# A change to a kernel

A Trainium2 kernel in raw Bass. Each change is traced through the code before it is run; then its result is given, and at the end why.

## The inputs

From the reference program:

~~~python
D_MODEL = 1024
BATCH = 1
SEQ = 512
DEPTH = 2
MLA_HEADS = 8
QK_NOPE_DIM = 64
QK_ROPE_DIM = 32
V_HEAD_DIM = 64
Q_LORA_RANK = 384
KV_LORA_RANK = 256
ROPE_THETA = 10000.0
Q_BLOCK = 128
MLA_WIDTH = MLA_HEADS * V_HEAD_DIM
POOL_WINDOWS = (2, 4, 8, 16)
POOL_GROUP_DIM = 64
POOL_WIDTH = len(POOL_WINDOWS) * POOL_GROUP_DIM
SG_HEADS = 4
SG_HEAD_DIM = 64
SG_WIDTH = SG_HEADS * SG_HEAD_DIM
SG_CHUNK = 128
D_MIX = MLA_WIDTH + POOL_WIDTH + SG_WIDTH
IN_COLS = Q_LORA_RANK + KV_LORA_RANK + QK_ROPE_DIM + POOL_WIDTH + 2 * SG_WIDTH
D_FF = -(-(8 * D_MODEL) // (3 * 256)) * 256
EPS = 1e-6
GRID_W = 64
CTX_LEN = 256
N_EVEN = (DEPTH + 1) // 2
N_ODD = DEPTH // 2
H_A = 4
DK_A = 128
DV_A = 128
H_B = 4
DK_B = 64
DV_B = 128
CONV_W = 3
CHUNK = 32
MIX_W = H_A * DV_A + H_B * DV_B
N_HEADS_C = 8
N_KV_C = 2
GROUP_C = N_HEADS_C // N_KV_C
HEAD_DIM = 128
AXIS_DIM = HEAD_DIM // 2
D_QKV_C = (N_HEADS_C + 2 * N_KV_C) * HEAD_DIM
D_FF_2 = ((8 * D_MODEL // 3 + 255) // 256) * 256
def setup_inputs(seed=0):
    out = dict(first_inputs(seed))
    for name, value in second_inputs(seed + 1).items():
        if name != "x":
            out[name + "_2"] = value
    return out
def setup_inputs(seed=0):
    import zlib
    import numpy as np
    out = dict(_drawn_inputs(seed))
    spreads = {}
    factors = {'q_norm': 8.0,
     'kv_norm': 6.834,
     'norm_g_2': 2.742,
     'hgrn_lb_2': 4.798,
     'ab_out_g_2': 8.0,
     'attn_qk_g_2': 8.0}
    for name, (base, spread) in spreads.items():
        noise = np.random.default_rng([zlib.crc32(name.encode()), seed]).standard_normal(out[name].shape)
        drawn = base * np.exp(spread * noise) if base else spread * noise
        out[name] = __import__('jax').numpy.asarray(drawn.astype(out[name].dtype))
    for name, factor in factors.items():
        out[name] = (out[name] * factor).astype(out[name].dtype)
    return out
~~~

## The kernel

This version passes the check below. Parts that the changes do not touch are left out, as marked.

~~~python
from contextlib import ExitStack, contextmanager
import numpy as np
import concourse.bass as bass
from concourse import mybir
F32 = mybir.dt.float32
F32R = mybir.dt.float32r
I32 = mybir.dt.int32
ALU = mybir.AluOpType
ACT = mybir.ActivationFunctionType
AX = mybir.AxisListType
P = 128
PICKED = 12
SIDE = 16
SHIFT = 0
T = 512
TC = 256
D = 1024
KD = D // P
# ... lines 19 to 26 left out
FT = F // P
QUARTERS = (6, 6, 6, 4)
SLOT = 2048
# ... lines 30 to 37 left out
    def did(self, engine, *names):
        self.n[engine] = self.n.get(engine, 0) + 1
        self.also(engine, *names)
        return 1
    def also(self, engine, *names):
        where = self.loop.get(engine)
        for name in names:
            self.marks[engine, name] = (self.n[engine], where[0] if where else None)
    def at(self, engine, name, i=None):
        marks, bodies = self.known
        if not marks:
            return 1
        n, loop = marks[engine, name]
        if loop is None:
            return n
        body, times = bodies[engine, loop]
        return n + (times - 1 if i is None else i) * body
# ... lines 55 to 69 left out
    def turns(self, engine, handle, name, times, done=0):
# ... lines 71 to 91 left out
    col = np.zeros((P, 4))
# ... lines 93 to 128 left out
    at, parts = {}, []
    for name, a in cols.items():
        a = np.ascontiguousarray(a, np.float32)
        at[name] = (sum(x.shape[1] for x in parts), a.shape[1])
        parts.append(a)
    return np.concatenate(parts, axis=1), at
def build(nc, a, out, scratch, known):
    tally = Tally(known)
    did, at, now = tally.did, tally.at, tally.now
    ctx = ExitStack()
    with ctx:
# ... lines 140 to 157 left out
        xT = keep("xT", [P, KD, T])
        hH, hL = keep("hH", [P, KD, T], F32R), keep("hL", [P, KD, T], F32R)
        raw = [keep(f"raw{s}", [P, SLOT]) for s in range(2)]
        WH0 = keep("WH0", [P, SLOT + SIDE], F32R)
        ncol, eps = keep("ncol", [P, 40]), keep("eps", [P, 1])
# ... lines 163 to 172 left out
        ht = keep("ht", [P, 2, T])
        rstd = keep("rstd", [P, T])
        ident, ones = keep("ident", [P, P]), keep("ones", [P, P])
# ... lines 176 to 195 left out
        vtok, _ = lay(end, ("vtok", [P, 4, NH * VD], F32))
        pm, pt0, send = lay(vend, ("pm", [P, 4, T], F32), ("pt0", [P, 4, T], F32))
        pt1, _ = lay(latents, ("pt1", [P, 4, T], F32))
        pt2, _ = lay(latents + size([P, 3, T]) * 2, ("pt2", [P, 4, T], F32))
        pt = (pt0, pt1, pt2)
        prow, vstage = lay(vend, ("prow", [P, 2, T + 2 * PAD], F32))
        pw, pd, vr, _ = lay(vstage, ("pw", [P, 2, T + 2 * PAD], F32), ("pd", [P, 2, T], F32), ("vr", [P, 16], F32))
        vsq, _ = lay(vstage, ("vsq", [P, 4 * SGW], F32))
        qT, kend = lay(send, ("qT", [P, NH, T], F32))
        kT, end1 = lay(kend, ("kT", [P, NH, T], F32))
        posi, posf, posn, _ = lay(send, ("posi", [P, T], I32), ("posf", [P, T], F32), ("posn", [P, T], F32))
        smx, _ = lay(end1, ("smx", [P, 4, 4], F32))
        FH, FL, silu, _ = lay(stage, ("FH", [P, QUARTERS[0], T], F32R), ("FL", [P, QUARTERS[0], T], F32R), ("silu", [P, 2, T], F32))
        w_s, w_sT, w_p, sgrow, _ = lay(stage + 76 * 1024, ("w_s", [P, 4, P], F32), ("w_sT", [P, 4, P], F32),
                                       ("w_p", [P, 2, P], F32), ("sgrow", [P, SGW], F32))
# ... lines 211 to 215 left out
        place_r, _ = lay(lasting2 - size([P, P]) - size([P, 8, P]), ("place_r", [P, 8, P], F32R))
        silu1, _ = lay(arena, ("silu1", [P, 2, T], F32))
        FH1, FL1, ctxend = lay(lasting2, ("FH1", [P, QUARTERS[0], T], F32R), ("FL1", [P, QUARTERS[0], T], F32R))
        cH, cL, ctxT1, _ = lay(lasting2, ("cH", [P, KD, TC], F32R), ("cL", [P, KD, TC], F32R), ("ctxT1", [P, KD, TC], F32))
        ctxin2, _ = lay(lasting2, ("ctxin2", [P, 2, D], F32))
        ctxin, _ = lay(stage + 76 * 1024, ("ctxin", [P, 2, D], F32))
# ... lines 222 to 271 left out
        class ContextPass:
            def __init__(self):
# ... lines 274 to 283 left out
                part = ctxend + 3 * size([P, HA, N])
# ... lines 285 to 304 left out
        PT_ = Latent()
        PC = ContextPass()
        gained, _ = lay(ctxend + 24 * 1024, ("gained", [P, 4, T], F32))
        ctxT, _ = lay(PT_.part, ("ctxT", [P, KD, TC], F32))
        ra_wk, rb_em, _ = lay(arena, ("ra_wk", [P, T], F32), ("rb_em", [P, T], F32))
# ... lines 310 to 314 left out
        FRESH_ROWS = {"t": 0, "m": KD}
# ... lines 316 to 320 left out
        j_y, j_tail = lay(j_end, ("j_y", [P, KD, T], F32))
        j_qH, _ = lay(j_end, ("j_qH", [P, NH, T], F32R))
        j_kH, c_kH, _ = lay(j_tail, ("j_kH", [P, 2, T], F32R), ("c_kH", [P, 2, TC], F32R))
        c_kL, _ = lay(arena, ("c_kL", [P, 2, TC], F32R))
        j_kL, _ = lay(lasting, ("j_kL", [P, 2, T], F32R))
        j_qL, _ = lay(lasting + size([P, 2, T]) + size([P, 4, 2 * P]), ("j_qL", [P, NH, T], F32R))
        five_rows = {"t": lay(PT_.five_at, ("t_five", [P, 5, T], F32))[0],
                     "m": lay(j_tail + size([P, 2, T]) + size([P, 2, TC]), ("m_five", [P, 5, T], F32))[0]}
        in_parts = lambda g: (j_qH[:, g, :], j_qL[:, g, :]) if g < NH else (j_kH[:, g - NH, :], j_kL[:, g - NH, :])
        PM = Pass("m", T, lasting + SHIFT)
        xin, _ = lay(latents, ("xin", [P, 4, D], F32))
        xtok, _ = lay(lasting + 28 * 1024 + SHIFT, ("xtok", [P, 4, D], F32))
        gdiag, _ = lay(arena, ("gdiag", [P, KD, P], F32))
        G = [ctx.enter_context(nc.psum_tensor(f"G{i}", [P, 512], F32)) for i in range(4)]
# ... lines 335 to 341 stand in the diff
        head_rows, _ = lay(j_tail + size([P, 2, T]) + size([P, 2, TC]), ("head_rows", [P, 2 * P], F32))
        SCORES = (*S, *M)
        RUNNING = {"t.y1": M[1], "m.y1": M[1]}
# ... lines 345 to 351 left out
        pe_done, act_done, dve_done = sem("pe_done"), sem("act_done"), sem("dve_done")
        raw_loaded = [[sem(f"raw_loaded{b}_{part}") for part in range(2)] for b in range(2)]
        weights_hi, weights_lo = sem("weights_hi"), sem("weights_lo")
# ... lines 355 to 360 left out
        x_added = sem("x_added")
# ... lines 362 to 367 left out
        first, size_of = {}, []
# ... lines 369 to 381 left out
        CHUNKS = len(size_of)
# ... lines 383 to 391 left out
        def parts(c):
            return (slice(0, cut_of[c]), slice(cut_of[c], size_of[c]))
# ... lines 394 to 407 left out
        def high(c):
            return WH[c % 2][:, SIDE:SIDE + SLOT] if c in beside else WH[c % 2][:, 0:SLOT]
        def low(c):
            return WL[c % 2][:, SIDE:SIDE + SLOT] if c in beside else WL[c % 2][:, 0:SLOT]
# ... lines 412 to 419 left out
        def shift(p, part):
            _, l, v = passes[p]
            return lambda k: mod[:, l, part * KD + k, v:v + 1]
# ... lines 423 to 431 left out
        def _(sp):
            def load(c, pieces):
                assert len(pieces) == sum(pieces_of[c])
                n = pieces_of[c][0]
                for part, some in enumerate((pieces[:n], pieces[n:])):
                    if c >= 2:
                        sp.wait_ge(weights_lo, 2 * (c - 2) + (1 if part == 0 and cut_of[c] <= cut_of[c - 2] else 2))
                    for dst, src in some:
                        sp.dma_start(dst, src).then_inc(raw_loaded[c % 2][part], 16)
            def columns(c, w, c0, cols=2 * P):
                view = slot(c, KD, cols)(raw)
                src = w[:, bass.ds(c0, cols)].rearrange("(k p) m -> p k m", p=P)
                return [(view[:, 2 * q:2 * q + 2, :], src[:, 2 * q:2 * q + 2, :]) for q in range(4)]
            def modulation(c):
                if c not in half_of:
                    return
                h = half_of[c]
                l, block, _, weights, _ = piece(h // 2)
                if c == first["t.gu0"]:
                    sp.wait_ge(x_added, FRESH_ROWS["t"] + KD)
                if h >= 2:
                    sp.wait_ge(dve_done, at("dve", f"ada.{h - 2}"))
                rows = a["ada_w_2"][l][KD // 2 * P * (h % 2):KD // 2 * P * (h % 2 + 1), block * 4 * P:block * 4 * P + 4 * P]
                sp.dma_start(weights[h % 2][:, :, :], rows.rearrange("(k p) m -> p k m", p=P)).then_inc(ada_loaded[h % 2], 16)
# ... lines 456 to 459 left out
            def feed_forward(n, w_g, g0, w_u, u0, w_d):
                for q, count in enumerate(QUARTERS):
                    for j in range(count):
                        t = first_tile[q] + j
                        c = first[f"{n}.gu{q}"] + j
                        view = raw[c % 2][:, :].rearrange("p (t k m) -> p t k m", t=2, k=KD)
                        pieces = []
                        for s, (w, at0) in enumerate(((w_g, g0), (w_u, u0))):
                            src = w[:, at0 + t * P:at0 + t * P + P].rearrange("(k p) m -> p k m", p=P)
                            pieces += [(view[:, s, 4 * i:4 * i + 4, :], src[:, 4 * i:4 * i + 4, :]) for i in range(2)]
                        load(c, pieces)
                        modulation(c - 1)
                    for c in range(first[f"{n}.dn{q}"], first[f"{n}.dn{q}"] + (4 if count == 6 else 2)):
                        cols = size_of[c] // count
                        o = (c - first[f"{n}.dn{q}"]) * cols
                        view = slot(c, count, cols)(raw)
                        src = w_d[first_tile[q] * P:first_tile[q + 1] * P, o:o + cols].rearrange("(k p) m -> p k m", p=P)
                        cuts = [count * i // 4 for i in range(5)]
                        load(c, [(view[:, cuts[i]:cuts[i + 1], :], src[:, cuts[i]:cuts[i + 1], :]) for i in range(4)])
                        modulation(c - 1)
            def column(dst, src, loaded=consts_loaded):
                sp.dma_start(dst, src, allow_slow_non_contiguous=True).then_inc(loaded, 16)
# ... lines 482 to 509 left out
            def first_block_weights(l):
# ... lines 511 to 516 left out
                view = raw[(c + 2) % 2][:, :].rearrange("p (t k m) -> p t k m", t=2, k=KD)
# ... lines 518 to 526 left out
                for n in range(2):
                    c = first[f"b{l}.uq"] + n
                    view = raw[c % 2][:, 0:1536].rearrange("p (k h m) -> p k h m", k=3, h=4)
# ... lines 530 to 533 left out
                view = raw[c % 2][:, :].rearrange("p (t k h m) -> p t k h m", t=2, k=2, h=NH)
# ... lines 535 to 541 left out
            def column_weights(p):
# ... lines 543 to 546 left out
                view = slot(c + 12, KD, P)(raw)
# ... lines 548 to 579 left out
        def _(pool):
# ... lines 581 to 584 left out
            def sides(l):
# ... lines 586 to 599 left out
                    pool.dma_start(w_p[r:r + 64, g // 2, r:r + 64], a["w_pool"][l, g]).then_inc(sides_loaded, 16)
                pool.dma_start(w_s[:, :, :], a["w_s"][l].rearrange("g p q -> p g q")).then_inc(sides_loaded, 16)
# ... lines 602 to 613 stand in the diff
            pool.dma_start(posi[:, :], a["positions"][0:1, :].broadcast_to([P, T])).then_inc(turns_loaded, 16)
            for dst, name in ((g_q, "q_norm"), (g_kv, "kv_norm")):
                for l in range(DEPTH):
                    pool.dma_start(dst[:, l, :], a[name][l].rearrange("(k p) -> p k", p=P), allow_slow_non_contiguous=True).then_inc(turns_loaded, 16)
            cut = first["b0.gu3"]
            low_parts(0, cut)
            sides(1)
            cut1 = first["b1.o"] + 2
            low_parts(cut, cut1)
            pool.wait_ge(pe_done, at("pe", "b1.att.scores"))
            pool.dma_start(ctxin[:, :, :], a["ctx_2"][0].rearrange("(t p) d -> p t d", p=P)).then_inc(ctx_loaded, 16)
            pool.wait_ge(pe_done, at("pe", f"b1.pv{NH // 2 - 1}"))
# ... lines 626 to 631 left out
            low_parts(cut1, cut2)
            pool.wait_ge(pe_done, at("pe", "b1.dn.last"))
            pool.dma_start(ctxin2[:, :, :], a["ctx_2"][0].rearrange("(t p) d -> p t d", p=P)).then_inc(ctx_loaded, 16)
            cut3 = first["m.qkv"] + 2
            def fresh_rows(n):
                for k in range(KD):
                    pool.wait_ge(dve_done, at("dve", f"{n}.d1.{k}"))
# ... lines 639 to 654 stand in the diff
        @block.scalar
        def _(act):
# ... lines 657 to 659 left out
            def hi(c):
                if c >= CHUNKS:
                    return
                assert c == hi_made[0], (c, hi_made)
                hi_made[0] += 1
                if c >= 2:
                    act.wait_ge(pe_done, at("pe", f"used.{c - 2}"))
                for part, cut in enumerate(parts(c)):
                    act.wait_ge(raw_loaded[c % 2][part], come(c, part))
                    nc.scalar.activation(high(c)[:, cut], raw[c % 2][:, cut], ACT.Copy).then_inc(weights_hi, 1)
# ... lines 670 to 719 left out
            def rounded(n, K, H, free, cols=T, shift=None, k0=0, temp=ht, late=None, late_at=None, then=None):
                for k in range(k0, K):
                    if k == (late_at or (0 if n in IN_BANKS and n != "b0.n1" else 2)) and late is not None:
                        hi(late)
                    act.wait_ge(dve_done, at("dve", f"{n}.h{k}"))
                    if k == 0:
                        act.wait_ge(pe_done, at("pe", free)) if free else None
                    if shift:
                        nc.scalar.activation(H[:, k, 0:cols], scaled_rows(n, temp, k, cols), ACT.Identity, bias=shift(k)).then_inc(act_done, did("act", f"{n}.H{k}"))
                    else:
                        nc.scalar.activation(H[:, k, 0:cols], scaled_rows(n, temp, k, cols), ACT.Copy).then_inc(act_done, did("act", f"{n}.H{k}"))
                    if then and k >= 2:
                        then(k - 2)
                if then:
                    then(K - 2)
                    then(K - 1)
# ... lines 736 to 1224 left out
            def high_head(k):
# ... lines 1226 to 1228 left out
                gate = PT_.ga[:, k, :] if k < HA else PT_.gb[:, k - HA, :]
# ... lines 1230 to 1266 left out
            def key_values():
                for k in range(6):
                    ended_square(k)
                yield
                for k in range(6, KD):
                    ended_square(k)
                stats_before[0] = "c.y2.sum"
                yield
                root("c.y2", TC // P, D)
                for _ in range(first_unit[3] - 2):
                    yield
                for k in range(KD):
                    added_square("k.n1", k, ctxT[:, k, :], lambda k: act.wait_ge(dve_done, at("dve", f"c.x2.{KD - 1}")))
                stats_before[0] = "k.n1.sum"
                yield
                root("k.n1", TC // P, D)
                yield
                rounded("k.n1", KD, PC.kH, None, TC, shift("k", 0), temp=sq)
# ... lines 1285 to 1292 left out
            def projected(n, y, N, K, after=()):
                c = first[f"{n}.o"]
                for k in range(K):
                    act.wait_ge(pe_done, at("pe", f"{n}.o{k}"))
                    nc.scalar.activation(y[:, k, :], out_bank(n, k)[:, 0:N], ACT.Copy).then_inc(act_done, did("act", f"{n}.y{k}"))
                    if n != "c":
# ... lines 1299 to 1301 left out
                        if k >= 3:
                            act.wait_ge(dve_done, at("dve", f"{n}.y1.cad{k - 2}"))
                        nc.scalar.activation(five_rows[n][:, k % 2, :] if k else S[0][:, :], y[:, k, :], ACT.Square, scale=mcols[:, passes[n][0], 1, k:k + 1])\
                            .then_inc(act_done, did("act", f"{n}.y1.c{k}"))
                    if k % 2 and k < KD - 1:
                        hi(c + 2 + k // 2)
                    for at_k, then in after:
                        if at_k == k:
                            then()
            def ended(n, y, N, which):
                if which == 1:
                    stats(f"{n}.y1", KD, None, None, N, k0=KD)
                else:
# ... lines 1315 to 1326 stand in the diff
            projected("c", PC.y, TC, KD, ((3, final_roots), (5, lambda: turned_context(2))))
            rounded("t.n1", KD, hH, f"c.o{KD - 1}", T, shift("t", 0), late=first["t.ab"] + 1, late_at=2)
            turned_context(3)
            act.dma_start(scratch[0], xT[:, :, :].rearrange("p k t -> p (k t)")).then_inc(x_out, 16)
            latent_columns()
            recurrence = latent_recurrence()
            next(recurrence)
            context_feed_forward(recurrence)
            rows_back()
# ... lines 1336 to 1342 stand in the diff
            nc.scalar.activation(sq[:, 0, :], kc[:, :, :].rearrange("p g t -> p (g t)"), ACT.Square).then_inc(act_done, did("act", "k.nk.sq"))
            stats_before[0] = "k.nk.sum"
            c = first["m.qkv"]
            turned = lambda g: j_qc[:, g, :] if g < NH else j_kl[:, g - NH, :]
            def head(j):
# ... lines 1348 to 1351 left out
                nc.scalar.activation(turned(g), G[j % 4][:, :], ACT.Copy).then_inc(act_done, did("act", f"m.h{g}"))
# ... lines 1353 to 1395 left out
            for s in range(4 * NH + 4):
# ... lines 1397 to 1400 left out
                if 3 <= s <= 4 * NH + 2:
# ... lines 1402 to 1405 left out
                    nc.scalar.activation(j_ptj[:, q % 2, 0:T], G[2 * (q % 2)][:, :], ACT.Copy).then_inc(act_done, did("act", f"m.pt{q}"))
                if s < 4 * NH:
                    act.wait_ge(dve_done, at("dve", f"m.nm{s}"))
                    if s >= 4:
                        act.wait_ge(pe_done, at("pe", f"m.pt{s - 4}"))
                    nc.scalar.activation(j_pm[:, s % 4, :], JOINT[s % 2][:, :], ACT.Exp, bias=jcol[:, s % 4, 3:4], scale=J_SCALE,
# ... lines 1412 to 1418 stand in the diff
            def here():
# ... lines 1420 to 1448 left out
            def norming(n, K, src, gain, H, L, cols=T, shift=None, temp=ht):
                def rest(k):
                    dve.wait_ge(act_done, at("act", f"{n}.H{k}"))
                    if shift:
                        V.scalar_tensor_tensor(L[:, k, 0:cols], scaled_rows(n, temp, k, cols), shift(k), H[:, k, 0:cols].bitcast(F32), ALU.add, ALU.subtract)\
                            .then_inc(dve_done, did("dve", f"{n}.L{k}"))
                    else:
                        V.tensor_tensor(L[:, k, 0:cols], scaled_rows(n, temp, k, cols), H[:, k, 0:cols].bitcast(F32), ALU.subtract)\
                            .then_inc(dve_done, did("dve", f"{n}.L{k}"))
# ... lines 1458 to 1473 left out
            def modulation(c):
                if c not in half_of:
                    return
                h = half_of[c]
                if h % 2 == 0 and h >= 4:
                    dve.wait_ge(pe_done, at("pe", f"ada.sum{h // 2 - 2}"))
                l, block, vs, weights, sums = piece(h // 2)
                b = h // 2 % 2
                dve.wait_ge(ada_loaded[h % 2], 16 * (h // 2 + 1))
                dve.wait_ge(dve_done, here())
                for k in range(KD // 2):
                    for i, v in enumerate(vs):
                        col = cvec[:, KD // 2 * (h % 2) + k, v:v + 1]
                        if k:
                            dve.wait_ge(dve_done, here() - (len(vs) - 1))
                        if k == 0 and h % 2 == 0:
                            V.tensor_scalar(sums[:, b, i, :], weights[h % 2][:, k, :], col, None, ALU.mult).then_inc(dve_done, did("dve", f"ada.{h}"))
                        else:
                            V.scalar_tensor_tensor(sums[:, b, i, :], weights[h % 2][:, k, :], col, sums[:, b, i, :], ALU.mult, ALU.add)\
                                .then_inc(dve_done, did("dve", f"ada.{h}"))
# ... lines 1494 to 1496 left out
            def modulated(p):
# ... lines 1498 to 1501 left out
                bias = ada_b[:, l, :].rearrange("p (b h c) -> p c h b", h=2, c=2)
# ... lines 1503 to 1507 left out
            def feed_forward(n, total, N=T, FH=FH, FL=FL, silu=silu, fresh=False, between=iter(()), last=None):
                for q, count in enumerate(QUARTERS):
                    for j in range(count):
# ... lines 1511 to 1514 left out
                        up = G[2 * (t % 2) + 1][:, 0:N]
# ... lines 1516 to 1790 left out
            def context_recurrence():
# ... lines 1792 to 1994 left out
                def rest(k):
                    dve.wait_ge(act_done, at("act", f"c.m.H{k}"))
                    own(V.tensor_tensor(hL[:, k, 0:N], ht[:, k % 2, 0:N], hH[:, k, 0:N].bitcast(F32), ALU.subtract), f"m.L{k}")
# ... lines 1998 to 2057 left out
            def fresh_sums(n, x):
                product = five_rows[n][:, 4, :]
                for k in range(KD):
# ... lines 2061 to 2065 left out
                    V.scalar_tensor_tensor(product if k else M[0][:, :], x[:, k, :], gain(n, 1)(k), out_bank(n, k)[:, :], ALU.mult, ALU.mult)\
                        .then_inc(dve_done, did("dve", f"{n}.y1.b{k}"))
                    if inner:
                        dve.wait_ge(act_done, at("act", f"{n}.y1.sq{k}"))
                        V.tensor_tensor(M[1][:, :] if k < KD - 2 else rstd[:, :], M[1][:, :], sq[:, k % 2, :], ALU.add).then_inc(dve_done, did("dve", f"{n}.y1.ad{k}"))
                        dve.wait_ge(dve_done, here())
                        V.tensor_tensor(M[0][:, :] if k < KD - 2 else five_rows[n][:, 3, :], M[0][:, :], product, ALU.add).then_inc(dve_done, did("dve", f"{n}.y1.bad{k}"))
                        dve.wait_ge(act_done, at("act", f"{n}.y1.c{k}"))
                        V.tensor_tensor(S[0][:, :] if k < KD - 2 else five_rows[n][:, 2, :], S[0][:, :], five_rows[n][:, k % 2, :], ALU.add).then_inc(dve_done, did("dve", f"{n}.y1.cad{k}"))
            def fresh_normed(n, y, x):
                r, crossed, gained_sums, both = ncol[:, 0:4], S[1][:, 0:4], S[1][:, 4:8], ncol[:, 4:8]
                gy, gx, sh = gain(n, 1), gain(n, 2), shift(n, 3)
                def update(k):
# ... lines 2079 to 2085 stand in the diff
                dve.wait_ge(dve_done, here())
                V.tensor_tensor(both, gained_sums, r, ALU.mult).then_inc(dve_done, did("dve", f"{n}.n2.cr"))
                dve.wait_ge(dve_done, here())
                V.scalar_tensor_tensor(both, crossed, 2.0, both, ALU.mult, ALU.add).then_inc(dve_done, did("dve", f"{n}.n2.b"))
                dve.wait_ge(dve_done, here())
                V.tensor_tensor(both, both, r, ALU.mult).then_inc(dve_done, did("dve", f"{n}.n2.br"))
                dve.wait_ge(dve_done, here())
                V.tensor_tensor(both, both, squared_x[:, int(n == "m"), :], ALU.add).then_inc(dve_done, did("dve", f"{n}.n2.abr"))
                dve.wait_ge(dve_done, here())
                V.tensor_scalar(squared_x[:, int(n == "m"), :], both, 0.0, None, ALU.max).then_inc(dve_done, did("dve", f"{n}.n2.var"))
                dve.wait_ge(pe_done, at("pe", f"{n}.y1.bc"))
                update(0)
                dve.wait_ge(act_done, at("act", f"{n}.n2.root"))
                V.reciprocal(ncol[:, 8:12], ncol[:, 12:16]).then_inc(dve_done, did("dve", f"{n}.n2.rec"))
                update(1)
# ... lines 2101 to 2114 stand in the diff
                fresh_normed(n, y1, x)
                feed_forward(n, ps.y2, N, ps.FH, ps.FL, ps.silu, fresh=True, between=between, last=f"{n}.y2")
                if n == "m":
                    added_sums("m.y2")
                    roots("m.y2")
                    for t in range(4):
                        for half in range(2):
                            dve.wait_ge(pe_done, at("pe", f"out.{t}{half}"))
                            dve.wait_ge(dve_done, here())
                            o = xtok[:, t, half * 512:half * 512 + 512]
                            V.scalar_tensor_tensor(o, OUT[t][half][:, :], ncol[:, t:t + 1], o, ALU.mult, ALU.add).then_inc(dve_done, did("dve", f"out.{t}{half}"))
                else:
                    added(n, 2, ps.y2, x, gain(p, 3), N)
# ... lines 2128 to 2203 left out
            def context_feed_forward(between):
                ps, total = PC, PC.y2
                for q, count in enumerate(QUARTERS):
                    for j in range(count):
# ... lines 2208 to 2210 left out
                        up, gate = bank[:, TC:2 * TC], ps.silu[:, t % 2, :]
# ... lines 2212 to 2430 left out
            def key_values():
                for k in range(1, 5):
                    ended_sum(k)
                yield
                for k in range(5, KD):
                    ended_sum(k)
                yield
                roots("c.y2", TC)
                yield
                dve.wait_ge(pe_done, at("pe", "c.y2.bc"))
                for half in range(2):
                    add_to("c", 2, PC.y2, ctxT, gain("c", 3), TC, 4 * half, 4 * half + 4, sq, S[0])
                    yield
                for _ in range(first_unit[3] - 5):
                    yield
                columns("k", (0,))
                added_sums("k.n1", TC)
                yield
                roots("k.n1", TC)
                yield
                dve.wait_ge(pe_done, at("pe", "k.n1.bc"))
                normed("k.n1", KD, lambda k: ctxT[:, k, :], gain("k", 0), PC.kH, PC.kL, TC, shift("k", 0), sq)
# ... lines 2453 to 2488 left out
            def head_low(g):
                high, low = in_parts(g)
# ... lines 2491 to 2515 left out
            for s in range(4 * NH + 4):
# ... lines 2517 to 2524 left out
                if s < 4 * NH:
                    dve.wait_ge(pe_done, at("pe", f"m.sc{s}"))
                    dve.wait_ge(dve_done, here())
                    col = jcol[:, s % 4, :]
# ... lines 2529 to 2531 left out
                if 1 <= s <= 4 * NH:
                    q = s - 1
                    col = jcol[:, q % 4, :]
# ... lines 2535 to 2546 left out
        def _(pe):
# ... lines 2548 to 2554 left out
            def streamed(c, groups, joint=False):
                pe.wait_ge(weights_hi, 2 * c + 2)
                for i, (dst, K, view, X, mark) in enumerate(groups):
                    for k in range(K):
                        xh, xl = X(k)
                        mm(dst, view(high(c), k), xh, start=(k == 0 and not (joint and i)), stop=False)
                        mm(dst, view(high(c), k), xl, start=False, stop=False)
                pe.wait_ge(weights_lo, 2 * c + 2)
                for i, (dst, K, view, X, mark) in enumerate(groups):
                    for k in range(K):
# ... lines 2565 to 2572 stand in the diff
                    for i, (dst, left, right, mark) in enumerate(groups):
                        (lh, ll), (rh, rl) = left(k), right(k)
                        for j, (x, y) in enumerate(((lh, rh), (lh, rl), (ll, rh))):
# ... lines 2576 to 2583 stand in the diff
                if n == "t.m" and k == HEAD_ORDER[1]:
                    turned_head(HA - 1)
                pe.wait_ge(act_done, at("act", f"{n}.H{k}"))
                pe.wait_ge(dve_done, at("dve", f"{n}.L{k}"))
            def weights_of(c, view):
                return lambda k: (view(high(c), k), view(low(c), k))
            def features(H, L, cols=T):
                return lambda k: (H[:, k, 0:cols], L[:, k, 0:cols])
            def chunk(c):
                pe.wait_ge(weights_lo, 2 * c + 2)
            stats_before = [None]
            AWAKE = {"b0.n1", "b0.n2", "b1.n1", "t.y1", "t.n2", "t.y2", "m.n1", "m.y1", "m.n2", "m.y2"}
            def keep_busy(n, times):
                if n in AWAKE:
                    if n == "t.n1":
                        pe.wait_ge(act_done, at("act", "ctx.7"))
                    for _ in range(times):
                        mm(S[0][:, 0:P], ident[:, :], ident[:, :], start=True, stop=True)
# ... lines 2602 to 2638 left out
            def turned_residual(k):
                pe.wait_ge(x_added, FRESH_ROWS["m"] + k + 1)
# ... lines 2641 to 2647 stand in the diff
                if stats_before[0]:
                    pe.wait_ge(dve_done, at("dve", stats_before[0]))
                if n in ADDED:
                    added_columns(n, K, cols)
                elif n in ROWS:
                    for k in range(K):
                        row_sums(n, k)
                        keep_busy(n, 1)
                    row_columns(n)
                else:
                    column_sums(n, K, cols, M[0], 0, lambda k: f"{n}.sq{k}")
                    tally.also("pe", f"{n}.sum")
                stats_before[0] = f"{n}.rec"
            def spread_roots(n, cols=T):
                keep_busy(n, 2)
                pe.wait_ge(dve_done, at("dve", f"{n}.rec"))
# ... lines 2664 to 2670 stand in the diff
                spread_roots(n, cols)
            def blocks(cols):
                return lambda b: (lambda w, k: w[:, 0:KD * cols].rearrange("p (k m) -> p k m", k=KD)[:, k, b * P:b * P + P])
            def sums_after(c):
                if c in half_of and half_of[c] % 2 and half_of[c] >= 3:
                    sums(half_of[c] // 2 - 1)
            summed = [0]
            def sums(p):
# ... lines 2679 to 2681 left out
                l, block, vs, _, part = piece(p)
                pe.wait_ge(dve_done, at("dve", f"ada.{2 * p + 1}"))
                chosen = pick[:, PICKED - 1 - block:PICKED + 31 - block]
                for v in vs:
                    same = [i for i, m in enumerate(modulations) if m[0] == l and v in m[2]]
                    for h in range(2):
                        r = 64 * v + 32 * h
                        last = mm(M[1][r:r + 32, 0:2 * P], chosen, part[:, p % 2, v, h * 2 * P:h * 2 * P + 2 * P], start=(p == same[0]), stop=(p == same[-1]))
                last.then_inc(pe_done, did("pe", f"ada.sum{p}"))
            def turned_sums(p):
                pe.wait_ge(dve_done, at("dve", f"ada.rows{p}"))
                for c in range(2):
                    last = nc.tensor.transpose(S[1][:, c * P:c * P + P], acc[:, 0, 0, c * P:c * P + P], ident[:, :])
                last.then_inc(pe_done, did("pe", f"ada.turned{p}"))
            def feed_forward(n, N=T, FH=FH, FL=FL, freed=(), between=iter(())):
# ... lines 2697 to 2702 stand in the diff
                            pe.wait_ge({"act": act_done, "dve": dve_done}[engine], at(engine, name))
                for q, count in enumerate(QUARTERS):
                    for j in range(count):
# ... lines 2706 to 2718 stand in the diff
                        sums_after(c)
                        next(between, None)
                    cols = size_of[first[f"{n}.dn{q}"]] // count
                    for k in range(0, KD, 2):
# ... lines 2723 to 2725 left out
                        b0 = (2 * (FT % 2) + k) % 4 if count == 4 else k % 4
                        lowered(c, [(G[b0 + s][:, 0:N], cols, o + s * P, f"{n}.dn{q}.{k + s}") for s in range(2)], count,
# ... lines 2728 to 2746 left out
            def lowered(c, outs, count, X, lows, joint=False):
                part = lambda w, k, cols, o: w[:, k * cols + o:k * cols + o + P]
                pe.wait_ge(weights_hi, 2 * c + 2)
                for ks in (range(count - 2), range(count - 2, count - 1), range(count - 1, count)):
                    if lows and ks[0] >= count - 2:
                        pe.wait_ge(dve_done, at("dve", lows[ks[0] - count]))
                    for i, (dst, cols, o, mark) in enumerate(outs):
                        for k in ks:
                            xh, xl = X(k)
# ... lines 2756 to 2765 left out
            def first_mixing(l):
# ... lines 2767 to 2772 left out
                X = features(hH, hL)
# ... lines 2774 to 3367 left out
            def key_values():
                for _ in range(2):
                    yield
                ended_columns()
                yield
                pe.wait_ge(dve_done, at("dve", "c.y2.rec"))
                to_all(S[0][:, 0:TC], 0).then_inc(pe_done, did("pe", "c.y2.bc"))
                for _ in range(first_unit[3] - 2):
                    yield
                feature_sums("k.n1", KD, TC)
                yield
                spread_roots("k.n1", TC)
                yield
# ... lines 3381 to 3444 left out
            def last_out(n, c):
                k, view = KD - 1, blocks(2 * P)(1)
                for q in range(KD):
                    for j, (x, y) in enumerate(((WH, hH), (WH, hL), (WL, hH))):
                        last = mm(out_bank(n, k)[:, :], view(x[c % 2], q), y[:, q, :], start=(q == 0 and j == 0), stop=(q == KD - 1 and j == 2))
                    if q == KD - 2:
                        if stats_before[0]:
                            pe.wait_ge(dve_done, at("dve", stats_before[0]))
                        pe.wait_ge(dve_done, at("dve", f"{n}.y1.cad{KD - 2}"))
# ... lines 3454 to 3457 left out
            def fresh_columns(n):
                keep_busy(f"{n}.y1", 4)
                pe.wait_ge(act_done, at("act", f"{n}.y1.sq{KD - 1}"))
                column_of(M[0], 0, sq[:, (KD - 1) % 2, :], False, True).then_inc(pe_done, did("pe", f"{n}.y1.sum"))
                pe.wait_ge(dve_done, at("dve", f"{n}.y1.b{KD - 1}"))
                column_of(S[1], 0, five_rows[n][:, 4, :], False, False)
                pe.wait_ge(act_done, at("act", f"{n}.y1.c{KD - 1}"))
# ... lines 3465 to 3473 stand in the diff
                if n != "m":
                    chunk(c)
                    opening(f"{n}.m", KD, [(out_bank(n, b)[:, 0:N], weights_of(c, blocks(2 * P)(b)), features(hH, hL, N), f"{n}.o{b}") for b in range(2)])
                    tally.also("pe", f"used.{c}")
                for k in range(2, KD):
                    c = first[f"{n}.o"] + k // 2
                    if k % 2 == 0:
                        chunk(c)
# ... lines 3482 to 3496 left out
            def second_half(ps, between=iter(())):
                n, N = ps.n, ps.N
                fresh_columns(n)
                feed_forward(n, N, ps.FH, ps.FL, between=between)
                if n == "t":
                    sums_with_keys()
# ... lines 3503 to 3672 left out
    table, at = tables()
# ... lines 3674 to 3683 left out
    _, known = program(({}, {}))
# ... lines 3685 to 3687 left out
~~~

## The check

Each version is built for the chip and then run in the instruction-level simulator with its race detector on. The run must end, and the outputs must be finite and agree with the reference within bounds. A version can fail by a data race, a semaphore race, a deadlock, NaN or inf, wrong values, a read of memory that it has not written, or a refusal by the build. The simulator fills memory that was never written with NaN and refuses most reads of bytes that still belong to an earlier tile.

## Change 1, to the kernel above

~~~diff
--- before.py
+++ after.py
@@ -335,7 +335,7 @@
         pairs = [ctx.enter_context(nc.psum_tensor(name, [P, 1024], F32)) for name in ("SS", "MM")]
         S, M = ([pair[:, 512 * i:512 * i + 512] for i in range(2)] for pair in pairs)
         JOINT = [pair[:, T - TC:T + T] for pair in pairs]
-        IN_BANKS = {"b0.n1", "b0.n2", "b1.n1", "t.n1", "t.n2", "m.n1", "m.n2"}
+        IN_BANKS = {"b0.n1", "b0.n2", "b1.n1", "t.n1", "m.n1"}
         def scaled_rows(n, temp, k, cols):
             return (S[1], M[0])[k % 2][:, 0:cols] if n in IN_BANKS else temp[:, k % 2, 0:cols]
         IN_ROWS = {f"b{l}.{i}" for l in range(DEPTH) for i in ("nq", "nkv")}
@@ -602,12 +602,14 @@
                 for g in range(2):
                     pool.dma_start(b_s[32 * g:32 * g + 1, :, :], a["b_s"][l:l + 1].rearrange("o (k g) p -> o g k p", g=2)[:, g]).then_inc(sides_loaded, 16)
                 pool.dma_start(sgrow[:, :], a["sg_norm"][l:l + 1, :].broadcast_to([P, SGW])).then_inc(sides_loaded, 16)
+            def low_part(c, part):
+                cut = parts(c)[part]
+                pool.wait_ge(weights_hi, 2 * c + part + 1)
+                nc.gpsimd.tensor_tensor(low(c)[:, cut], raw[c % 2][:, cut], high(c)[:, cut].bitcast(F32), ALU.subtract).then_inc(weights_lo, 1)
             def low_parts(c0, c1):
                 for c in range(c0, c1):
-                    for part, cut in enumerate(parts(c)):
-                        pool.wait_ge(weights_hi, 2 * c + part + 1)
-                        nc.gpsimd.tensor_tensor(low(c)[:, cut], raw[c % 2][:, cut], high(c)[:, cut].bitcast(F32), ALU.subtract)\
-                            .then_inc(weights_lo, 1)
+                    for part in range(2):
+                        low_part(c, part)
             sides(0)
             c0, n = a["at"]["rope_cols"]
             pool.dma_start(rope_cols[:, :], a["tables"][:, c0:c0 + n]).then_inc(turns_loaded, 16)
@@ -639,16 +641,20 @@
                     nc.gpsimd.tensor_tensor(xT[:, k, :], xT[:, k, :], ht[:, k % 2, :], ALU.add).then_inc(x_added, 1)
             seam = first["t.o"] + 5
             low_parts(cut2, seam)
+            low_part(seam, 0)
             fresh_rows("t")
-            low_parts(seam, cut3)
+            low_part(seam, 1)
+            low_parts(seam + 1, cut3)
             pool.wait_ge(dve_done, at("dve", "t.x2.7"))
             for dst, name in ((cos2[:, :], "cos2"), (sin2[:, :], "sin2"), (swap2[:, :], "swap2")):
                 c0, n = a["at"][name]
                 pool.dma_start(dst, a["tables"][:, c0:c0 + n]).then_inc(axial_loaded, 16)
             seam = first["m.o"] + 5
             low_parts(cut3, seam)
+            low_part(seam, 0)
             fresh_rows("m")
-            low_parts(seam, CHUNKS)
+            low_part(seam, 1)
+            low_parts(seam + 1, CHUNKS)
         EARLY = {"b1.n1": {1: (0, 1), 2: (2, 3), 3: (4, 5)}, "m.y2": {1: (0, 1), 2: (2, 3), 3: (4, 5)}, "t.y2": {2: (0, 1, 2, 3), 3: (4, 5)}}
         ADDED = {*(f"b{l}.n{i}" for l in range(DEPTH) for i in (1, 2)), "fin", "c.n1", "t.n1", "c.n2", "k.n1",
                  *(f"{n}.y{i}" for n in "ctm" for i in (1, 2))}
@@ -1315,12 +1321,18 @@
                     stats(f"{n}.y2", KD, lambda k: y[:, k, :], lambda k: act.wait_ge(dve_done, at("dve", f"{n}.down3.{k}")), N, k0=6)
             def kept_tokens(k):
                 act.wait_ge(pe_done, at("pe", f"m.xt{k}"))
-                nc.scalar.activation(xtok[:, :, k * P:k * P + P], G[2 + k % 2][:, :].rearrange("p (t f) -> p t f", t=4), ACT.Copy)\
+                nc.scalar.activation(xtok[:, :, k * P:k * P + P], (S[1], M[0])[k % 2][:, :].rearrange("p (t f) -> p t f", t=4), ACT.Copy)\
                     .then_inc(act_done, did("act", f"m.xt{k}"))
-            def second_half(ps, x, between=iter(())):
+            def second_half(ps, y1, between=iter(())):
                 n, N = ps.n, ps.N
+                hi(first[f"{n}.o"] + 5)
                 root_of_fresh(n)
-                rounded(f"{n}.n2", KD, hH, f"{n}.o{KD - 1}", N, shift(n, 3), late=first[f"{n}.o"] + 5, late_at=6, then=kept_tokens if n == "m" else None)
+                act.wait_ge(pe_done, at("pe", f"{n}.o{KD - 1}"))
+                for k in range(KD):
+                    act.wait_ge(dve_done, at("dve", f"{n}.n2.h{k}"))
+                    nc.scalar.activation(hH[:, k, :], y1[:, k, :], ACT.Identity, bias=shift(n, 3)(k)).then_inc(act_done, did("act", f"{n}.n2.H{k}"))
+                    if n == "m":
+                        kept_tokens(k)
                 feed_forward(n, ps.silu, N, between, (f"{n}.y2", lambda n, k: (ps.y2[:, k, :], lambda k: act.wait_ge(dve_done, at("dve", f"{n}.down3.{k}")))))
                 ended(n, ps.y2, N, 2)
             stats_before[0] = "fin.sum"
@@ -1336,7 +1348,7 @@
             latent_heads()
             projected("t", PT_.y, T, KD)
             ended("t", PT_.y, T, 1)
-            second_half(PT_, xT, key_values())
+            second_half(PT_, PT_.y, key_values())
             stats("m.n1", KD, lambda k: xT[:, k, :], lambda k: act.wait_ge(dve_done, at("dve", f"t.x2.{k}")))
             rounded("m.n1", KD, hH, f"t.up{FT - 1}", T, shift("m", 0), late=first["m.qkv"] + 1, late_at=3, then=lambda k: values_out() if k == 3 else None)
             act.wait_ge(act_done, at("act", "k.k1"))
@@ -1412,7 +1424,7 @@
                                          accum_out=jcol[:, s % 4, 4:5]).then_inc(act_done, did("act", f"m.exp{s}"))
             projected("m", j_y, T, KD)
             ended("m", j_y, T, 1)
-            second_half(PM, xT)
+            second_half(PM, j_y)
         @block.vector
         def _(dve):
             V = nc.vector
@@ -2079,7 +2091,7 @@
                     V.scalar_tensor_tensor(ht[:, k % 2, :], y[:, k, :], gy(k), M[1][:, :], ALU.mult, ALU.mult).then_inc(dve_done, did("dve", f"{n}.d1.{k}"))
                 def rest(k):
                     dve.wait_ge(act_done, at("act", f"{n}.n2.H{k}"))
-                    V.scalar_tensor_tensor(hL[:, k, :], scaled_rows(f"{n}.n2", ht, k, T), sh(k), hH[:, k, :].bitcast(F32), ALU.add, ALU.subtract)\
+                    V.scalar_tensor_tensor(hL[:, k, :], y[:, k, :], sh(k), hH[:, k, :].bitcast(F32), ALU.add, ALU.subtract)\
                         .then_inc(dve_done, did("dve", f"{n}.n2.L{k}"))
                 roots(f"{n}.y1")
                 dve.wait_ge(pe_done, at("pe", f"{n}.y1.sums"))
@@ -2101,14 +2113,12 @@
                 dve.wait_ge(pe_done, at("pe", f"{n}.n2.bc"))
                 for k in range(KD):
                     dve.wait_ge(x_added, FRESH_ROWS[n] + k + 1)
-                    if k >= 2:
-                        dve.wait_ge(dve_done, at("dve", f"{n}.n2.L{k - 2}"))
-                    V.scalar_tensor_tensor(scaled_rows(f"{n}.n2", ht, k, T), x[:, k, :], gx(k), S[0][:, :], ALU.mult, ALU.mult).then_inc(dve_done, did("dve", f"{n}.n2.h{k}"))
+                    dve.wait_ge(dve_done, at("dve", f"{n}.d1.{k}"))
+                    V.scalar_tensor_tensor(y[:, k, :], x[:, k, :], gx(k), S[0][:, :], ALU.mult, ALU.mult).then_inc(dve_done, did("dve", f"{n}.n2.h{k}"))
                     if k + 2 < KD:
                         update(k + 2)
-                    if k >= 1:
-                        rest(k - 1)
-                rest(KD - 1)
+                for k in range(KD):
+                    rest(k)
             def second_half(ps, x, p, y1, between=iter(())):
                 n, N = ps.n, ps.N
                 fresh_sums(n, x)
@@ -2565,8 +2575,7 @@
                         last = mm(dst, view(low(c), k), X(k)[0], start=False, stop=(k == K - 1 and not (joint and i == 0)))
                     last.then_inc(pe_done, did("pe", mark))
             def opening(n, K, groups, joint=False):
-                if n not in ("t.n2", "m.n2"):
-                    keep_busy(n, 8)
+                keep_busy(n, 8)
                 order = HEAD_ORDER if n == "t.m" else range(K)
                 for k in order:
                     came(n, k)
@@ -2576,8 +2585,36 @@
                             last = mm(dst, x, y, start=(k == order[0] and j == 0 and not (joint and i)), stop=(k == K - 1 and j == 2 and not (joint and i == 0)))
                         if k == K - 1:
                             last.then_inc(pe_done, did("pe", mark))
-                    if n == "m.n2":
+            def opening_two(n, c, X, tiles):
+                (gate0, up0), (gate1, up1) = tiles
+                chunk(c)
+                pe.wait_ge(weights_lo, 2 * c + 3)
+                for k in range(KD):
+                    if n == "m":
                         turned_residual(k)
+                    pe.wait_ge(act_done, at("act", f"{n}.n2.H{k}"))
+                    xh = X(k)[0]
+                    for dst, view, _ in (gate0, up0):
+                        mm(dst, view(high(c), k), xh, start=(k == 0), stop=False)
+                        mm(dst, view(low(c), k), xh, start=False, stop=False)
+                    for dst, view, _ in (gate1, up1):
+                        mm(dst, view(high(c + 1), k), xh, start=(k == 0), stop=False)
+                    mm(gate1[0], gate1[1](low(c + 1), k), xh, start=False, stop=False)
+                chunk(c + 1)
+                for k in range(KD):
+                    xh, xl = X(k)
+                    mm(up1[0], up1[1](low(c + 1), k), xh, start=False, stop=False)
+                    pe.wait_ge(dve_done, at("dve", f"{n}.n2.L{k}"))
+                    for dst, view, mark in (gate0, up0):
+                        last = mm(dst, view(high(c), k), xl, start=False, stop=(k == KD - 1))
+                        if k == KD - 1:
+                            last.then_inc(pe_done, did("pe", mark))
+                tally.also("pe", f"used.{c}")
+                for dst, view, mark in (gate1, up1):
+                    for k in range(KD):
+                        last = mm(dst, view(high(c + 1), k), X(k)[1], start=False, stop=(k == KD - 1))
+                    last.then_inc(pe_done, did("pe", mark))
+                tally.also("pe", f"used.{c + 1}")
             def came(n, k):
                 if n == "b0.n1" and k == KD // 2:
                     pe.wait_ge(weights_lo, 2)
@@ -2641,7 +2678,7 @@
                 if k >= 2:
                     pe.wait_ge(act_done, at("act", f"m.xt{k - 2}"))
                 for t in range(4):
-                    last = nc.tensor.transpose(G[2 + k % 2][:, t * P:t * P + P], xT[:, k, t * P:t * P + P], ident[:, :])
+                    last = nc.tensor.transpose((S[1], M[0])[k % 2][:, t * P:t * P + P], xT[:, k, t * P:t * P + P], ident[:, :])
                 last.then_inc(pe_done, did("pe", f"m.xt{k}"))
             def feature_sums(n, K, cols=T):
                 keep_busy(n, 8)
@@ -2664,7 +2701,7 @@
                 (rows_to_all(M[1][:, 0:cols], nrow) if n in IN_ROWS else to_all(M[1][:, 0:cols], 0)).then_inc(pe_done, did("pe", f"{n}.bc"))
             def to_all(dst, col):
                 for t in range(dst.shape[-1] // P):
-                    last = mm(dst[:, t * P:t * P + P], ncol[:, col + t:col + t + 1].broadcast_to([P, P]), ident[:, :], start=True, stop=True)
+                    last = nc.tensor.transpose(dst[:, t * P:t * P + P], ncol[:, col + t:col + t + 1].broadcast_to([P, P]), ident[:, :])
                 return last
             def stats(n, K, cols=T):
                 feature_sums(n, K, cols)
@@ -2697,6 +2734,7 @@
                 X = features(hH, hL, N)
                 side = lambda s: (lambda w, k: w[:, :].rearrange("p (t k m) -> p t k m", t=2, k=KD)[:, s, k, :])
                 freed = list(freed)
+                both = []
                 def free_banks():
                     if len(freed) >= 2:
                         for engine, name in freed[-2]:
@@ -2706,13 +2744,20 @@
                         t = first_tile[q] + j
                         c = first[f"{n}.gu{q}"] + j
                         groups = [(G[2 * (t % 2) + s][:, 0:N], KD, side(s), X, f"{n}.{g}{t}") for s, g in enumerate(("gate", "up"))]
+                        if n in ("t", "m") and t < 2:
+                            both.append([(G[2 * t + s][:, 0:N], side(s), f"{n}.{g}{t}") for s, g in enumerate(("gate", "up"))])
+                            if t == 1:
+                                opening_two(n, c - 1, X, both)
+                                for i in range(2):
+                                    freed.append((("act", f"{n}.silu{i}"), ("dve", f"{n}.FL{i}")))
+                                    sums_after(c - 1 + i)
+                                    next(between, None)
+                            continue
                         free_banks()
                         if t == 0:
                             chunk(c)
                             opening(f"{n}.n2", KD, [(dst, weights_of(c, view), X, mark) for dst, _, view, _, mark in groups])
                         else:
-                            if n == "m" and t == 1:
-                                pe.wait_ge(act_done, at("act", f"m.xt{KD - 1}"))
                             streamed(c, groups)
                         tally.also("pe", f"used.{c}")
                         freed.append((("act", f"{n}.silu{t}"), ("dve", f"{n}.FL{t}")))
@@ -3465,9 +3510,12 @@
                 column_of(S[1], 4, five_rows[n][:, (KD - 1) % 2, :], False, True).then_inc(pe_done, did("pe", f"{n}.y1.sums"))
                 pe.wait_ge(dve_done, at("dve", f"{n}.y1.rec"))
                 to_all(M[1][:, :], 0).then_inc(pe_done, did("pe", f"{n}.y1.bc"))
-                keep_busy(f"{n}.n2", 8)
+                keep_busy(f"{n}.n2", 4)
                 pe.wait_ge(dve_done, at("dve", f"{n}.n2.rec"))
                 to_all(S[0][:, :], 8).then_inc(pe_done, did("pe", f"{n}.n2.bc"))
+                if n == "t":
+                    for _ in range(6):
+                        mm(G[0][:, 0:P], ident[:, :], ident[:, :], start=True, stop=True)
                 stats_before[0] = f"{n}.n2.rec"
             def project_out(n, N, after=()):
                 c = first[f"{n}.o"]
~~~

### Trace

1. Hunks in order.
   - IN_BANKS drops t.n2 and m.n2.
   - Pool `low_part` splits a chunk. Part 0 of `seam = first["t.o"] + 5` (likewise m) moves ahead of `fresh_rows`; weights_hi, weights_lo, x_added.
   - ACT `kept_tokens` reads S[1]/M[0] instead of G[2]/G[3].
   - ACT `second_half` takes y1, calls `hi` first and reads y1 for H.
   - The two callers pass PT_.y and j_y.
   - DVE `rest` reads y; h writes y in place after a d1 wait; all L run after all h.
   - PE `opening` loses its special case; `opening_two` opens G[0..3] with chunks c and c+1.
   - `turned_residual` writes S[1]/M[0].
   - `to_all` becomes a transpose.
   - PE `feed_forward` merges tiles 0 and 1.
   - `fresh_columns` has fewer fillers, plus six into G[0] for t.

2. Does the pool split deadlock? The out projection has chunks o..o+3, so o+4 is gu0 and seam o+5 is gu0+1. `projected` calls hi(c+2), hi(c+3), hi(c+4), so hi(o+5) is next in the `hi_made` count. It waits for used.{o+3}, marked by the last projection before `fresh_columns`; nothing there needs `root_of_fresh`. SP issues `load(gu0+1)` before `modulation(gu0)`, hence before its x_added wait. Pool part 0 can therefore finish, fresh_rows follows, then part 1. No cycle.

3. Are all halves of high(c+1) ready in `opening_two`? `pe.wait_ge(weights_lo, 2 * c + 3)` proves low and high part 0. up1 reads the second half, whose increment is weights_hi 2c+4, not waited on directly. ACT issues both parts of hi before H0, and PE waits for H0. The Trainium skill's PSUM page calls ScalarE's queue strict FIFO, so both copies precede H0. Low of gate1 must lie in part 0: the gate half is elements 0..1023 of 2048, and the cut is in lines left out. Low of up1 follows `chunk(c + 1)`.

4. PSUM accumulation: each of the four groups owns one G bank, starts at k=0 and stops at k=7. gate0 and up0 receive hh, lh and then hl; gate1 and up1 receive the same three products. No second start clears an open group. The six t fillers in G[0] precede gate0 on PE, after waits on y1.c7, b7 and n2.rec, so readers of the projection banks are finished. For later tiles, at t=2 `freed[-2]` is tile 0's entry, as it should be.

5. Does the token path stall? On m, PE transposes row k before waiting for H.k; at k=2 it needs m.xt0, which ACT does after H0. ACT then waits for m.xt1, already issued ahead of PE's H1 wait. Rows 3 and 7 repeat the pattern. S[1] held column sums read before n2.rec and M[0] sums read before y1.rec; PE waited on both.

6. `to_all`: input column c broadcast to [P,P], transposed, gives out[j,q] = c[q], which is what the earlier product with ident gave. Input and output are both F32, which the PSUM page allows for a transpose.

7. DVE order inside y: h.k writes y[k] after `dve.wait_ge(dve_done, at("dve", f"{n}.d1.{k}"))`, closing write-after-read. ht[k%2] is rewritten by update(k+2) only after x_added k+1. L.k waits on H.k, which waited on h.k, closing read-after-write. hL's last PE readers precede o7, on which ACT waits before H0.

8. Who else uses y's bytes now that y lives longer? Formerly y[7] was last read by d1.7. Now h.0..h.7 write y, and ACT H and DVE L read it until L7. Feed-forward silu writes need gate0, whose last product waits for L7, so those are closed.

9. The SP queue is different. Its modulation code has `if c == first["t.gu0"]: sp.wait_ge(x_added, FRESH_ROWS["t"] + KD)`, then a DMA into `weights[h % 2]`, with buffers returned by `piece(h // 2)`. The wait opens at x_added = 8, when the pool has added row 7.

10. What can x_added = 8 be releasing? Pool has finished ht and DVE has finished d1.7. ht is a `keep` tensor of 2*512*4 = 4096 bytes; one weights half is 4*512*4 = 8192 bytes. The two halves are 16384 bytes, exactly 8*512*4 for y. The t_five rows were finished earlier, once the column sums were taken, and would need no wait for row 7. The released buffer fitting this wait is PT_.y. The `lay` call for these weights is left out, so the overlap is inferred, not printed.

11. Under that overlap, run the end: pool adds row 7 and x_added reaches 8. SP may then issue the DMA for t.gu0. DVE waits for the same value before h.7 and afterwards runs L0..L7 from y. ACT still reads y in H7. Neither is ordered with the DMA: the h>=2 wait on ada.{h-2} names an older modulation, and no n2.L7 wait was added to SP. A modulation-weight DMA behind this wait writes y while DVE and ACT use it.

12. The m pass: xtok's overlap with j_y would matter likewise, since xt0 now precedes L0; j_end is left out. PE between-steps merely run after tile 1, which has no DVE feed-forward dependency, so no cycle appears.

13. Weighing: deadlock, banks, accumulation and operand forms close. The remaining fault is the longer life of PT_.y against an SP release condition left as it was. The likely result is a data race between the modulation-weight DMA and the n2 reads or writes of y; the omitted layout is the uncertainty.

Verdict before the run: it fails with a data race (chance of passing: 40 in 100).

### Result

The version failed with a data race.

~~~text
RaceCondition: Single-core race (core 0)
WRITE(adaw1_150) without proper synchronization with prior op READ(t_y_164) which is DVE instruction #2051, but this WRITE is only synchronized with DVE instructions through #2048. The current op is SDMA packets on HWDGE queue of SP (qSPDynamicHW) engines 0,1,2,3,4,5,6,7,8,9,10,11,12,13,14,15 (#795 on engine 0).
Prior Instruction I-11176 : DVE TensorScalarPtr wait:S[act_done]>=770 out=[dt.float32r@hL_51_set:[[4096, 128], [1, 512]]] in=[dt.float32@t_y_164_set:[[4096, 128], [1, 512]], dt.float32@mod_79_set+48:[[192, 128], [1, 1]], dt.float32@hH_50_set:[[4096, 128], [1, 512]]] op0=AluOpType.add reverse0=False op1=AluOpType.subtract reverse1=False apply_transpose=False is_tensor_scalar_addr=False is_scalar_tensor_tensor=True is_tensor_tensor_scan=False negate_second_output=False  update:S[dve_done]++1
Current Instruction I-1435 :  SP DMACopy wait:S[dve_done]>=521 out=[dt.float32@adaw1_150_set:[[2048, 128], [512, 4], [1, 512]]] in=[dt.float32@ada_w_2_in_set+9439232:[[6144, 128], [786432, 4], [1, 512]]] queue=qSPDynamicHW mode=Copy oob_is_err=True cce_op=AluOpType.bypass single_packet=False ant_dge_precooked=True  update:S[ada_loaded1]+=16
~~~

## Trying a fix

Step 11 found it. adaw1_150 is the weight buffer that the DMA writes over the released y. SP's x_added wait covers d1.7, #2048; h6, h7 and then L0 follow, so L0 is #2051, reading t_y_164. The >=521 wait is ada.{h - 2}. SP must await t.n2.L7, which also covers ACT's reads.

~~~diff
--- before.py
+++ after.py
@@ -449,5 +449,5 @@
                 l, block, _, weights, _ = piece(h // 2)
                 if c == first["t.gu0"]:
-                    sp.wait_ge(x_added, FRESH_ROWS["t"] + KD)
+                    sp.wait_ge(dve_done, at("dve", f"t.n2.L{KD - 1}"))
                 if h >= 2:
                     sp.wait_ge(dve_done, at("dve", f"ada.{h - 2}"))
~~~

L7 ends DVE's reads of y and has waited for H7, the last ACT read; h.7 waited for x_added 8, so the old condition stays covered. Both chunks of the opening are loaded before this wait, and L7 needs no later load, so no deadlock appears. The main risk is a fault that this race hid, such as xtok against j_y, or the left-out cut of the second chunk. Chance of passing: 76 in 100.

The patched version passed the check.

The run confirms that the new wait closes the race and adds no deadlock; the patched version was not run on a chip. It cures the fault. Given up is the overlap of this weight DMA with L0 to L7, and SP's loads from chunk `first["t.gu0"] + 2` on queue behind the same wait. Neither risk named in the forecast, xtok against j_y or the left-out cut, appeared in this check; the lines that would rule them out are left out.

## Why change 1 failed

The deciding rule: a DMA may refill bytes only after every read and write of their earlier contents, on every engine.

Before the change, y's last use in this stage was `d1.7`. Pool raises `x_added` for row 7 only after waiting for that instruction, so `sp.wait_ge(x_added, FRESH_ROWS["t"] + KD)` protected y from the weights.

A chip has the same gap: no printed wait keeps the weights from landing before L0 reads, and hL would then be wrong.

The trace in hindsight. The verdict was right. Steps 9 to 11 decided it: the `x_added` release left as it was, and L0 to L7 still reading y. The overlap in step 10 was inferred from sizes (two halves of 8192 bytes, 16384 for y), since the layout is left out; the run confirms it for one of the two weight buffers.

Step 12 is false in "xt0 now precedes L0": L0 waits for `m.n2.H0` and follows h.7 on DVE, while ACT issues xt0 after H0, so nothing printed orders the two. Its j_y and xtok overlap was a guess. The patched version leaves those lines as they were, and it passed.

Step 3 rested on a cut that is left out.

To carry over. When a change makes an existing buffer serve as scratch for a later stage, find every DMA or engine instruction that later writes those bytes, and check that it is ordered after the new reads and writes on every engine.
